# A change to a kernel

A Trainium2 kernel in raw Bass. Each change is traced through the code before it is run; then its result is given, and at the end why.

## The inputs

From the reference program:

~~~python
D_MODEL = 1024
BATCH = 1
SEQ = 256
DEPTH = 1
PLE_DIM = 256
EPS = 1e-6
SSD_HEADS = 16
SSD_HEAD_DIM = 64
SSD_INNER = SSD_HEADS * SSD_HEAD_DIM
SSD_GROUPS = 2
SSD_STATE = 64
SSD_CONV = 4
SSD_CHUNK = 128
SSD_CONV_CH = SSD_INNER + 2 * SSD_GROUPS * SSD_STATE
ATT_HEADS = 16
ATT_HEAD_DIM = 64
ATT_INNER = ATT_HEADS * ATT_HEAD_DIM
MOBA_BLOCK = 256
MOBA_TOPK = 3
MOBA_QCHUNK = 16
ROPE_THETA = 10000.0
IN_SPLITS = (SSD_INNER, SSD_CONV_CH, SSD_HEADS, ATT_INNER, ATT_INNER, ATT_INNER, D_MODEL, D_MODEL)
IN_WIDTH = 7440
N_GROUPS = 4
EXPERTS_PER_GROUP = 8
TOPK_IN_GROUP = 2
D_EXPERT = 256
CHUNK = 64
HEAD_SIZE = 64
D_RWKV = D_MODEL
N_RWKV_HEADS = D_RWKV // HEAD_SIZE
D_CONV = D_MODEL
CONV_WIDTH = 31
D_DECAY_LORA = 64
D_AAA_LORA = 64
D_GATE_LORA = 128
D_FF = 4 * D_MODEL
N_BRANCHES = 2
RMS_EPS = 1e-6
LN_EPS = 1e-5
GN_EPS = 64e-5
DECAY_OFFSET = 0.5
COL_RKV = 3 * D_RWKV
COL_GLU = 2 * D_CONV
COL_GATE = N_BRANCHES * D_MODEL
_drawn_inputs = setup_inputs
def setup_inputs(seed=0):
    out = dict(first_inputs(seed))
    for name, value in second_inputs(seed + 1).items():
        if name != "x":
            out[name + "_2"] = value
    return out
def setup_inputs(seed=0):
    import zlib
    import numpy as np
    out = dict(_drawn_inputs(seed))
    spreads = {}
    factors = {'b_router_group': 8.0,
     'b_router_expert': 3.037,
     'ple_norm_w': 5.988,
     'b_gate_2': 3.402,
     'aaa_a0_2': 4.016,
     'k_k_2': 47.617,
     'k_a_2': 3.591,
     'ln_x_g_2': 4.08,
     'ln_x_b_2': 8.0,
     'conv_b_2': 4.31,
     'conv_ln_g_2': 3.192,
     'conv_ln_b_2': 8.0,
     'norm_ff_g_2': 3.181}
    for name, (base, spread) in spreads.items():
        noise = np.random.default_rng([zlib.crc32(name.encode()), seed]).standard_normal(out[name].shape)
        drawn = base * np.exp(spread * noise) if base else spread * noise
        out[name] = __import__('jax').numpy.asarray(drawn.astype(out[name].dtype))
    for name, factor in factors.items():
        out[name] = (out[name] * factor).astype(out[name].dtype)
    return out
~~~

## The kernel

This version passes the check below. Parts that the changes do not touch are left out, as marked.

~~~python
import math
from contextlib import ExitStack
import numpy as np
import concourse.bass as bass
from concourse import mybir
F32 = mybir.dt.float32
F32R = mybir.dt.float32r
I32 = mybir.dt.int32
ALU = mybir.AluOpType
ACT = mybir.ActivationFunctionType
AX = mybir.AxisListType
ds = bass.ds
P = 128
SEQ = 256
NT = SEQ // P
D = 1024
KC = D // P
# ... lines 18 to 22 left out
TW = 512
QF = 2 * TW
RING = 4
MOE_RING = 12
PROJ_RING = 6
C_Z, C_XBC, C_DT, C_Q, C_K, C_V, C_GS, C_GA = 0, 1024, 2304, 2320, 3344, 4368, 5392, 6416
NH, DH = 16, 64
# ... lines 30 to 36 left out
Q_MOE = Q_OUT + 8
N_EXP = 32
DE = 256
Q_PLE = Q_MOE + 6 * N_EXP
Q_GATE = Q_PLE
Q_IN2 = Q_GATE + 8
# ... lines 43 to 53 left out
        at = sum(x.shape[1] for x in parts)
# ... lines 55 to 84 left out
        self.eng, self.sem, self.base, self.n = eng, sem, 0, 0
    def mark(self, ins):
        ins.then_inc(self.sem, 1)
        self.n += 1
    def settle(self):
        self.eng.wait_ge(self.sem, self.base + self.n)
    def step(self, ins):
        self.mark(ins)
        self.settle()
# ... lines 94 to 100 left out
class Again:
    def __init__(self, sem, before):
        self.sem, self.before = sem, before
    def at(self, n):
        return self.sem, self.before + n
# ... lines 106 to 119 left out
def at_turn(counts, n, i, per):
    if not per:
# ... lines 122 to 131 stand in the diff
        def sb(name, shape, dt=F32):
            return ctx.enter_context(nc.sbuf_tensor(name, shape, dt))
# ... lines 134 to 136 left out
        whi = sb("whi", [P, RING, QF], F32R)
        wlo = sb("wlo", [P, RING, QF], F32R)
        const = sb("const", [P, N_CONST])
        cols = sb("cols", [P, len(NORMS), KC])
        mul = sb("mul", [P, 3, KC])
        xres = sb("xres", [P, NT, D])
        t0h = sb("t0h", [P, KC, SEQ], F32R)
        t0l = sb("t0l", [P, KC, SEQ], F32R)
        t1h = sb("t1h", [P, 4, SEQ], F32R)
        t1l = sb("t1l", [P, 4, SEQ], F32R)
        proj_at = nc.sbuf_base
        proj = sb("proj", [P, NT, IN_W])
        WORK = 14320
# ... lines 150 to 155 stand in the diff
            return const[:, a:b]
        ident = con("ident")
        def carve(at, *shape):
            n = int(np.prod(shape))
            assert at + n <= WORK, (at, n)
            v = work[:, at:at + n]
            if len(shape) == 1:
                return v
            names = "abcd"[:len(shape)]
            return v.rearrange(f"p ({' '.join(names)}) -> p {' '.join(names)}", **dict(zip(names, shape)))
        def rounded_over(base, name, at, *shape):
            return nc.alloc_sbuf_tensor_at(name, [P, *shape], F32R, offset=base + 4 * at)
# ... lines 168 to 175 left out
        hi_ready = sem("hi_ready")
        lo_by_pool = sem("lo_by_pool")
        lo_by_dve = sem("lo_by_dve")
        quarter_done = sem("quarter_done")
        consts_loaded = sem("consts_loaded")
        x_loaded, early_ready = sem("x_loaded"), sem("early_ready")
        vec_loaded = sem("vec_loaded")
# ... lines 183 to 197 left out
        def wait_low(eng, n, i=0, per=0):
            if Q_MOE - 2 <= n < Q_PLE:
                eng.wait_ge(lo_by_dve, LOW_DONE[n] + per * i)
            else:
                eng.wait_ge(lo_by_dve if split_by_vector(n) else lo_by_pool, at_turn(LOW_DONE, n, i, per))
        def load(sp, n, pairs, i=0, per=0):
# ... lines 204 to 208 left out
        def split_high(act, n, i=0, per=0, width=QF):
            s = n % RING
            full, loaded = raw_event(n)
            act.wait_ge(full, at_turn(RAW_DONE, n, i, per) + loaded)
            wait_from(act, quarter_done, n - RING + 1 + per * i)
            nc.scalar.activation(whi[:, s, 0:width], raw_of(n)[:, 0:width], ACT.Copy).then_inc(hi_ready, 1)
# ... lines 215 to 220 left out
        def times(dst, hi, lo, wh, wl, first, last):
            nc.tensor.matmul(dst, hi, wh, start=first, stop=False)
            nc.tensor.matmul(dst, hi, wl, start=False, stop=False)
            return nc.tensor.matmul(dst, lo, wh, start=False, stop=last)
        def pair_view(buf, n, width):
            return buf[:, n % RING, 0:2 * width].rearrange("p (k n) -> p k n", k=2)
        def wide_quarter(pe, n, q, dst, hi, lo, width=TW, i=0, per=0, begun=False):
# ... lines 228 to 246 left out
        def load_square(sp, n, w, quarters=range(8), order="(k p) n -> p k n"):
            v = w.rearrange(order, k=KC)
            for j in quarters:
                c, q, m = j // 4, j % 4, n + j
                load(sp, m, [(pair_view(raw, m, TW), v[:, 2 * q:2 * q + 2, c * TW:(c + 1) * TW])])
        def square_product(pe, n, hi, lo, waits, turn=None):
            for s, v in waits:
                pe.wait_ge(s, v)
            for c in range(2):
                for q in range(4):
                    if turn is not None and c == 0:
                        pe.wait_ge(*turn.done(2 * q + 2))
                    wide_quarter(pe, n + 4 * c + q, q, bank[2 * c:2 * c + 2], hi, lo)
# ... lines 260 to 272 left out
            def done(self, chunks=KC):
                return self.low, self.chunks + chunks
# ... lines 275 to 286 left out
            def act(self, act, used, chunks=range(KC)):
                wait_from(act, quarter_done, used)
                for k in chunks:
                    if k % 2 == 0:
                        act.wait_ge(*self.written(k // 2 + 1))
                    scale = 1.0 if self.gain is None else self.gain[:, k:k + 1]
                    nc.scalar.activation(self.hi[:, k, :], self.part(k), ACT.Copy if self.gain is None else ACT.Identity,
                                         scale=scale).then_inc(self.high, 1)
# ... lines 295 to 320 left out
            def ready(self, tiles=NT):
                return self.normed, NT * self.scaled_before + tiles
            def act_table(self, act):
                nc.scalar.activation(early[:, self.before:self.before + 1],
                                     ident[:, 0:1] if self.before else early[:, 0:1], ACT.Sqrt)
            def act_squares(self, act, part, ready):
                f = slice(part * D // self.parts, (part + 1) * D // self.parts)
                for t in range(NT):
                    act.wait_ge(*ready(t))
                    at = NT * part + t
                    nc.scalar.activation(self.xn[:, t, f], self.src[:, t, f], ACT.Square,
                                         accum_out=self.stat[:, at:at + 1]).then_inc(self.squared, 1)
            def act_root(self, act):
                act.wait_ge(self.mean, self.before + 1)
                nc.scalar.activation(self.stat[:, 0:NT], self.stat[:, 0:NT], ACT.Sqrt).then_inc(self.root, 1)
            def act(self, act, ready):
                self.act_table(act)
                for part in range(self.parts):
                    self.act_squares(act, part, lambda t: ready(part, t))
                self.act_root(act)
# ... lines 341 to 351 left out
            def dve_factor(self, dve, order):
                self.dve_mean(dve, order)
                self.dve_inverse(dve, order)
            def dve_mean(self, dve, order):
                dve.wait_ge(self.squared, self.all_squared)
                if self.parts == 2:
                    order.step(nc.vector.tensor_tensor(self.stat[:, 0:NT], self.stat[:, 0:NT], self.stat[:, NT:2 * NT],
                                                       ALU.add))
                nc.vector.tensor_scalar(self.stat[:, 0:NT], self.stat[:, 0:NT], 1.0 / D, EPS,
                                        ALU.mult, ALU.add).then_inc(self.mean, 1)
            def dve_inverse(self, dve, order):
                dve.wait_ge(self.root, self.before + 1)
                order.step(nc.vector.reciprocal(self.stat[:, 0:NT], self.stat[:, 0:NT]))
        def gain(name):
            return cols[:, NORMS.index(name), :]
        def chunk_gain(name):
            return cols[:, len(BY_ROW) + BY_CHUNK.index(name), :]
        xn = carve(0, NT, D)
        stat = tiny(0, 8)
# ... lines 371 to 390 left out
        ecum = tiny(298, NT, 16)
# ... lines 392 to 397 stand in the diff
        conv_done, conv_active = sem("conv_done"), sem("conv_active")
# ... lines 399 to 422 left out
        sin_arg, sin_done = sem("sin_arg"), sem("sin_done")
# ... lines 424 to 437 left out
        def sp_block1(sp):
            v = A["x"][0].rearrange("(t p) n -> p t n", p=P)
            sp.dma_start(xres[:, :, 0:TW], v[:, :, 0:TW]).then_inc(x_loaded, 16)
            for p, j in enumerate(TILES1):
                for q in range(4):
                    n = Q_IN + 4 * p + q
                    load(sp, n, [(pair_view(raw, n, IN_TW), in_views(q, j))])
                    if n == Q_IN:
                        sp.dma_start(xres[:, :, TW:D], v[:, :, TW:D]).then_inc(vec_loaded, 16)
            load_square(sp, Q_SSD, A["w_ssd_out"][0])
            load_square(sp, Q_ATT, A["w_attn_out"][0])
            load_square(sp, Q_OUT, A["w_out"][0])
        def row(ap, n):
# ... lines 451 to 457 stand in the diff
            for j, name in enumerate(BY_CHUNK):
                v = A[name] if name == "final_norm_w" else A[name][0]
                act.dma_start(rows[50 + KC * j:50 + KC * (j + 1), :], v.rearrange("(k p) -> k p", k=KC)).then_inc(vec_loaded, 16)
            act.dma_start(rows[0:40, :], A["conv_w"][0].rearrange("w (k p) -> (w k) p", p=P)).then_inc(vec_loaded, 16)
# ... lines 462 to 468 stand in the diff
        def pool_stream(pool):
# ... lines 470 to 487 left out
            with pool.Fori(0, (Q_END - ahead) // 4) as j:
                for q in range(4):
# ... lines 490 to 496 stand in the diff
                wait_from(pe, evac_in, NT * (p - 1))
                for q in range(4):
                    if p == 0:
                        pe.wait_ge(*turn_a.done(2 * q + 2))
# ... lines 501 to 567 left out
                mm = nc.tensor.matmul(bank[6][:, 32 * t + 16:32 * t + 32], con("ones"), dA[:, t, :],
                                      start=True, stop=True)
# ... lines 570 to 619 left out
        def dve_ssd(dve, order):
# ... lines 621 to 627 left out
            for b in range(XCH // 2):
                dve.wait_ge(xbc_turned, b + 1)
                src = bank[4 + b % 4][:, :].rearrange("p (k s) -> p k s", k=2)
# ... lines 631 to 637 stand in the diff
# ... lines 638 to 985 left out
        def lay(at, *shape):
            n = int(np.prod(shape))
            assert at + n <= NT * IN_W
            v = pw[:, at:at + n]
            if len(shape) == 1:
                return v
            names = "abcd"[:len(shape)]
            return v.rearrange(f"p ({' '.join(names)}) -> p {' '.join(names)}", **dict(zip(names, shape)))
# ... lines 994 to 1018 left out
        emb = lay(6600, NT, DE)
        ple = lay(7112, NT, D)
        logit_t = carve(4096, SEQ)[0:36]
# ... lines 1022 to 1028 stand in the diff
        norm_m = RmsNorm(xres, xn, stat, 2)
        eh, el_ = rounded_over(proj_at, "eh", 0, KC, SEQ), rounded_over(proj_at, "el", 2048, KC, SEQ)
        turn_e = Turn(xres, chunk_gain("moe_norm_w"), eh, el_)
# ... lines 1032 to 1036 left out
        e2_arg, e2_done, weights_ready, combed, comb_ready, back_turned, back_ready = (
            sem(s) for s in ("e2_arg", "e2_done", "weights_ready", "combed", "comb_ready", "back_turned", "back_ready"))
# ... lines 1039 to 1046 left out
        def gu_loads(sp, n, e, q, u=0, per=0):
# ... lines 1048 to 1053 left out
        def down_load(sp, n, e, c, u=0, per=0):
# ... lines 1055 to 1089 left out
            act.dma_start(fnw, row(A["final_norm_w"], D)).then_inc(emb_loaded.sem, 16)
        inverse_ready = Again(dec_arg, 1)
        def act_router(act):
# ... lines 1093 to 1110 left out
            for t in range(NT):
                nc.scalar.activation(by_chunk(xn[:, t, :]), in_rows(xres[:, t, :]), ACT.Copy,
                                     scale=stat[:, t:t + 1]).then_inc(norm_m.normed, 1)
# ... lines 1114 to 1121 left out
        def act_ple_half(act, h):
            for t in range(NT):
                act.wait_ge(*ple_done.at(2 * h + t + 1))
                nc.scalar.copy(ple[:, t, 512 * h:512 * h + 512], bank[PLE_BANK[h][t]][:, :]).then_inc(ple_copied, 1)
        def act_gather_half(act, b):
# ... lines 1127 to 1133 stand in the diff
                                      w_emb[:, k, 512 * h:512 * h + 512], start=k == 0, stop=k == 1)
            mm.then_inc(ple_done.sem, 1)
        def pe_router(pe):
            def logits(chunks):
                for k in chunks:
                    pe.wait_ge(*turn_e.done(k + 1))
# ... lines 1140 to 1159 left out
            nc.tensor.matmul(bank[2][:, NG:2 * NG], con("ones"), one_g[:, 0, :], start=False, stop=True,
                             skip_group_check=True)
            nc.tensor.matmul(bank[2][:, 2 * NG:4 * NG], con("ones"), one_g.rearrange("p t g -> p (t g)"), start=True,
                             stop=True).then_inc(ranked, 1)
# ... lines 1164 to 1287 left out
        def act_gather(act, J, par):
            act.wait_ge(xg_raw, 2 * J + 2)
            nc.scalar.activation(t0h[:, :, par * P:(par + 1) * P], xgf, ACT.Copy).then_inc(xg_high, 1)
        def dve_gather_low(dve, J, par):
            dve.wait_ge(xg_high, J + 1)
            s = slice(par * P, (par + 1) * P)
            nc.vector.tensor_tensor(t0l[:, :, s], xgf, t0h[:, :, s].bitcast(F32), ALU.subtract).then_inc(xg_low, 1)
        def pe_experts(pe):
            pe.wait_ge(zeroed, 1)
# ... lines 1297 to 1310 stand in the diff
                for c in range(2):
                    tr = nc.tensor.transpose(bank[2][:, c * P:(c + 1) * P],
                                             hid[e_par].rearrange("p (f c) -> p f c", c=2)[:, :, c], ident)
                tr.then_inc(hid_turned, 1)
# ... lines 1315 to 1328 stand in the diff
                for q in range(4):
                    if not (isinstance(E, int) and E == N_EXP - 1):
                        gate_up(m + q, q, E + 1, 1 - b, (J + last) % 2, i, per)
# ... lines 1332 to 1347 left out
            for J in range(NG):
# ... lines 1349 to 1360 left out
                block(J, EG * J + 6, 0, n + 36)
# ... lines 1362 to 1372 stand in the diff
            for z in range(4):
# ... lines 1374 to 1418 left out
        def dve_experts(dve):
# ... lines 1420 to 1454 left out
            for J in range(NG):
# ... lines 1456 to 1463 left out
                    dve_gather_low(dve, J + 1, (J + 1) % 2)
# ... lines 1465 to 1471 stand in the diff
            eng.wait_ge(flag_ready, 1)
            return eng.value_load(flag[0:1, 0:1], min_val=0, max_val=1)
        def sp_overflow(sp):
            with sp.If(overflowing(sp) == 1):
# ... lines 1476 to 1479 left out
                with sp.Fori(0, EG) as e:
                    sp.wait_ge(ov["zeroed"], e + 1)
                    for j, name in enumerate(("w_exp_gate", "w_exp_up")):
                        v = A[name][0].rearrange("g e (p k) n -> p (g e) k n", k=KC)[:, ds(g * EG + e, 1), :, :]
                        sp.dma_start(over_gu[:, :, DE * j:DE * j + DE].unsqueeze(1), v).then_inc(ov["loaded"], 16)
                    v = A["w_exp_down"][0].rearrange("g e (p k) n -> p (g e) k n", k=2)[:, ds(g * EG + e, 1), :, :]
# ... lines 1486 to 1492 stand in the diff
# ... lines 1493 to 1511 left out
                for z in range(4):
                    t, h = z // 2, z % 2
# ... lines 1514 to 1521 stand in the diff
                    act.wait_ge(ov["up"], e + 1)
                    nc.scalar.activation(sg[0], bank[0][:, 0:DE], ACT.Silu).then_inc(ov["silu"], 1)
        def dve_overflow(dve):
# ... lines 1525 to 1546 left out
# ... lines 1547 to 1588 stand in the diff
        hT = lay(0, KC, SEQ)
        lora_lerp = lay(2048, KC, SEQ)
# ... lines 1591 to 1596 left out
        gate_bias = gates[0:1, 1, :]
# ... lines 1598 to 1600 left out
        lora_in = carve(6384, KC, SEQ)
# ... lines 1602 to 1604 left out
# ... lines 1605 to 1612 stand in the diff
# ... lines 1613 to 1616 left out
        taps2_turned = Again(taps_turned, 2)
        taps2_ready = Again(taps_ready, 2)
# ... lines 1619 to 1625 stand in the diff
# ... lines 1626 to 1631 left out
        xw_ready, lora_mid, lora_ones = (
            sem(s) for s in ("xw_ready", "lora_mid", "lora_ones"))
# ... lines 1634 to 1641 left out
# ... lines 1642 to 1648 stand in the diff
                    load(sp, n, [(pair_view(raw, n, TW), v[:, 2 * q:2 * q + 2, c * TW:(c + 1) * TW])])
            load_square(sp, Q_CONV, A["w_conv_proj_2"][0], order="(p k) n -> p k n")
# ... lines 1651 to 1665 left out
# ... lines 1666 to 1677 stand in the diff
            ld(g2, A["gate_g2_2"][0])
            ld(kk_row, row(A["k_k_2"][0], D))
# ... lines 1680 to 1687 left out
# ... lines 1688 to 1695 stand in the diff
                for q in range(4):
                    if p >= GATES2 and q == 0:
# ... lines 1698 to 1704 stand in the diff
# ... lines 1705 to 1713 left out
            def first_chunks():
                pe.wait_ge(*lora_loaded.at(N_LORA))
                for j in range(2):
                    tr = nc.tensor.transpose(bank[6][:, j * P:(j + 1) * P], rows2[:, j, :], ident)
# ... lines 1718 to 1724 stand in the diff
            pe.wait_ge(xw_ready, 2)
# ... lines 1726 to 1763 left out
# ... lines 1764 to 1773 stand in the diff
                act.dma_start(rowbuf[p % 2], row(A["mu_rkv_2"][0][(p - RKV2) * TW:(p - RKV2 + 1) * TW], TW)
# ... lines 1775 to 1794 stand in the diff
                    act.dma_start(s[1:SPREAD + 1, :, :], rkv[0:SPREAD, :, f]).then_inc(shift_loaded[p % 2], 16)
                    act.dma_start(s[SPREAD + 1:P, :, :], rkv[SPREAD:P - 1, :, f]).then_inc(shift_loaded[p % 2], 16)
                    act.dma_start(s[0:1, 1, :], rkv[P - 1:P, 0, f]).then_inc(shift_loaded[p % 2], 16)
# ... lines 1798 to 1843 left out
        def shift(dve, order, p):
# ... lines 1845 to 1854 left out
            if p < GATES2 - 2:
# ... lines 1856 to 1870 stand in the diff
            for j, c in enumerate((slice(0, 64), slice(64, P), slice(P, 2 * P))):
                order.mark(nc.vector.tensor_tensor(lora_lerp[:, :, c], lora_in[:, :, c],
# ... lines 1873 to 1878 stand in the diff
                for t in range(NT):
                    nc.vector.tensor_tensor(glu[:, t, f], glu[:, t, f], glu[:, t, g], ALU.mult).then_inc(glu_ready.sem, 1)
# ... lines 1881 to 1968 left out
                                         bias=gain("conv_ln_b_2")[:, k:k + 1]).then_inc(c_active.sem, 1)
# ... lines 1970 to 2320 left out
        def act_heads(act):
# ... lines 2322 to 2391 left out
            def first():
                copy_ar(0, 0)
                act.wait_ge(kk_squared, 1)
# ... lines 2395 to 2401 stand in the diff
                step(0, 0, tail=False)
# ... lines 2403 to 2406 left out
            def last():
# ... lines 2408 to 2642 left out
        mixed2 = Again(mixed, 4)
# ... lines 2644 to 2747 left out
        def act_out2(act):
# ... lines 2749 to 2795 left out
            for t in range(NT):
# ... lines 2797 to 2804 left out
                nc.scalar.activation(xres[:, t, 0:TW], weighed[:, t, 0:TW], ACT.Copy,
                                     scale=last_stat[:, t, 0:1]).then_inc(scaled_left.sem, 1)
        def dve_out2(dve, order):
            for c in range(2):
                dve.wait_ge(quarter_done, Q_RWKV + c + 7)
                for t in range(NT):
                    o = merged2[:, t, c * TW:(c + 1) * TW]
                    order.step(nc.vector.tensor_tensor(o, o, bank[2 * c + t][:, :], ALU.mult))
                    nc.vector.tensor_tensor(o, o, gates[:, t, D + c * TW:D + (c + 1) * TW], ALU.add).then_inc(merged2_ready.sem, 1)
            turn_o.dve(dve)
            for c in range(2):
# ... lines 2816 to 2822 stand in the diff
            nc.vector.tensor_copy(stat[:, 2:4], stat[:, 0:2]).then_inc(factor_ready.sem, 1)
# ... lines 2824 to 2928 left out
~~~

## The check

Each version is built for the chip and then run in the instruction-level simulator with its race detector on. The run must end, and the outputs must be finite and agree with the reference within bounds. A version can fail by a data race, a semaphore race, a deadlock, NaN or inf, wrong values, a read of memory that it has not written, or a refusal by the build. The simulator fills memory that was never written with NaN and refuses most reads of bytes that still belong to an earlier tile.

## Change 1, to the kernel above

~~~diff
--- before.py
+++ after.py
@@ -122,10 +122,10 @@
         return counts[n]
     span = JOB if per < JOB and JOB % per == 0 and n + JOB < Q_PLE and n >= Q_MOE - PROJ_RING else per
     return counts[n] + (counts[n + span] - counts[n]) * per // span * i
-BY_ROW = ["attn_norm_w", "moe_norm_w", "ple_norm_w", "norm_mix_g_2", "conv_ln_g_2", "conv_ln_b_2"]
-BY_CHUNK = ["ssd_norm_w", "norm_ff_g_2", "moe_norm_w"]
+BY_ROW = ["attn_norm_w", "moe_norm_w", "conv_ln_g_2", "conv_ln_b_2"]
+BY_CHUNK = ["ssd_norm_w", "norm_ff_g_2", "moe_norm_w", "ple_norm_w", "norm_mix_g_2", "final_norm_w"]
 NORMS = BY_ROW + BY_CHUNK
-TURNED = 50 + KC * len(BY_CHUNK)
+TURNED = 50 + KC * len(BY_CHUNK) + 3 * KC
 def build(nc, A, out):
     ctx = ExitStack()
     with ctx:
@@ -150,6 +150,7 @@
         work_at = nc.sbuf_base
         work = sb("work", [P, WORK])
         small = sb("small", [P, 360])
+        factors = sb("factors", [P, 16])
         bank = [ctx.enter_context(nc.psum_tensor(f"bank{b}", [P, 512], F32)) for b in range(8)]
         def con(name):
             a, b = CONST[name]
@@ -392,6 +393,7 @@
         edec = tiny(330, 16)
         acum = dif[:, 0, 0, 0:64].rearrange("p (t a h) -> p t a h", t=NT, a=2)
         rows = carve(13470, P)
+        first_rows = carve(13598, P)[0:KC]
         cum = carve(13598, NT, 2, 16)
         xbc_turned, xbc_copied = sem("xbc_turned"), sem("xbc_copied")
         taps_turned, taps_ready = sem("taps_turned"), sem("taps_ready")
@@ -451,7 +453,7 @@
             return ap.rearrange("(a n) -> a n", a=1).to_broadcast([P, n])
         def act_loads(act):
             act.dma_start(const[:, 0:P], A["const"][:, 0:P]).then_inc(consts_loaded, 16)
-            act.dma_start(rows[96:96 + KC, :], A[NORMS[0]][0].rearrange("(k p) -> k p", k=KC)).then_inc(consts_loaded, 16)
+            act.dma_start(first_rows, A[NORMS[0]][0].rearrange("(k p) -> k p", k=KC)).then_inc(consts_loaded, 16)
         def act_vectors(act):
             for j, name in enumerate(BY_ROW[1:]):
                 act.dma_start(cols[:, 1 + j, :], A[name][0].rearrange("(p k) -> p k", k=KC)).then_inc(vec_loaded, 16)
@@ -462,7 +464,8 @@
             act.dma_start(rows[40:50, :], A["conv_b"][0].rearrange("(k p) -> k p", p=P)).then_inc(vec_loaded, 16)
             for dst, name in ((dtb, "dt_bias"), (alog, "a_log"), (dsk, "d_skip")):
                 act.dma_start(dst, row(A[name][0], NH)).then_inc(vec_loaded, 16)
-            act.dma_start(mul[:, :, :], A["mu_lora_2"][0].rearrange("a (p k) -> p a k", k=KC)).then_inc(vec_loaded, 16)
+            act.dma_start(rows[TURNED - 3 * KC:TURNED, :], A["mu_lora_2"][0].rearrange("a (k p) -> (a k) p", p=P)
+                          ).then_inc(vec_loaded, 16)
             with nc.allow_non_contiguous_dma(reason="256 positions, one per partition"):
                 act.dma_start(posi[:, :], A["positions"][0].rearrange("(t p) -> p t", p=P)).then_inc(pos_loaded, 16)
         N_VEC = 16 * (len(NORMS) + 6)
@@ -490,7 +493,7 @@
                     split_low(pool, ahead + q, j, 4)
         def pe_in(pe):
             pe.wait_ge(consts_loaded, 32)
-            nc.tensor.transpose(bank[0][:, 0:KC], rows[96:96 + KC, :], ident[96:96 + KC, 96:96 + KC]).then_inc(taps_turned, 1)
+            nc.tensor.transpose(bank[0][:, 0:KC], first_rows, ident[0:KC, 0:KC]).then_inc(taps_turned, 1)
             turn_a.pe(pe, [(x_loaded, 16)], (0, 1))
             turn_a.pe(pe, [(vec_loaded, 16)], (2, 3))
             def tile(p):
@@ -631,7 +634,10 @@
                 nc.vector.tensor_copy(xbcT[:, 2 * b:2 * b + 2, PAD:PAD + SEQ], src).then_inc(xbc_copied, 1)
             dve.wait_ge(taps_turned, 2)
             order.mark(nc.vector.tensor_copy(cols[:, len(BY_ROW):len(NORMS), :].rearrange("p a k -> p (a k)"),
-                                             bank[5][:, 50:TURNED]))
+                                             bank[5][:, 50:TURNED - 3 * KC]))
+            order.step(nc.vector.tensor_copy(mul[:, :, :].rearrange("p a k -> p (a k)"), bank[5][:, TURNED - 3 * KC:TURNED]))
+            order.mark(nc.vector.tensor_tensor(chunk_gain("norm_mix_g_2"), chunk_gain("norm_mix_g_2"),
+                                               chunk_gain("final_norm_w"), ALU.mult))
             nc.vector.tensor_copy(cwT, bank[5][:, 0:50]).then_inc(taps_ready, 1)
             dve.wait_ge(xbc_copied, XCH // 2)
             dve.wait_ge(taps_ready, 2)
@@ -1022,7 +1028,7 @@
         emb_t = carve(4352, 2, SEQ)
         w_emb = lay(10184, 2, D)
         fnw = lay(9160, D)
-        sgate = lay(10184, NT, D)
+        sgate = carve(0, NT, D)
         emb_turned, emb_copied, ple_copied = (sem(s) for s in ("emb_turned", "emb_copied", "ple_copied"))
         emb_loaded = Again(pos_loaded, 16)
         ple_done = Again(z_active, NT)
@@ -1127,7 +1133,7 @@
             act.wait_ge(xg_raw, b + 1)
             ready = half_high.sem if b == 0 else xg_high
             nc.scalar.activation(t0h[:, 4 * b:4 * b + 4, 0:P], xgf[:, 4 * b:4 * b + 4, :], ACT.Copy).then_inc(ready, 1)
-        PLE_BANK = ((4, 5), (2, 1))
+        PLE_BANK = ((0, 1), (6, 7))
         def pe_ple_unit(pe, h, t):
             for k in range(2):
                 mm = nc.tensor.matmul(bank[PLE_BANK[h][t]][:, :], emb_t[:, k, t * P:(t + 1) * P],
@@ -1297,14 +1303,19 @@
             def gate_up(n, q, E, e_par, par, u, per):
                 if q == 0:
                     pe.wait_ge(hid_ready, E + 1)
-                wait_low(pe, n, u, per)
+                pe.wait_ge(hi_ready, n + 1 + per * u)
                 s = n % RING
                 wh, wl = (w[:, s, :].rearrange("p (a k n) -> p a k n", a=2, k=2) for w in (whi, wlo))
                 dst = bank[e_par][:, :].rearrange("p (a n) -> p a n", a=2)
                 r = slice(par * P, (par + 1) * P)
                 for kk in range(2):
                     k = 2 * q + kk
-                    mm = times(dst, t0h[:, k, r], t0l[:, k, r], wh[:, :, kk, :], wl[:, :, kk, :], k == 0, k == KC - 1)
+                    nc.tensor.matmul(dst, t0h[:, k, r], wh[:, :, kk, :], start=k == 0, stop=False)
+                    nc.tensor.matmul(dst, t0l[:, k, r], wh[:, :, kk, :], start=False, stop=False)
+                wait_low(pe, n, u, per)
+                for kk in range(2):
+                    k = 2 * q + kk
+                    mm = nc.tensor.matmul(dst, t0h[:, k, r], wl[:, :, kk, :], start=False, stop=k == KC - 1)
                 mm.then_inc(quarter_done, 1)
             def turn_hidden(E, e_par):
                 pe.wait_ge(hid_ready, E + 3)
@@ -1315,14 +1326,16 @@
             def down(n, c, E, e_par, u, per, first=False, last=False):
                 if c == 0:
                     pe.wait_ge(hid_low, E + 1)
-                wait_low(pe, n, u, per)
+                pe.wait_ge(hi_ready, n + 1 + per * u)
                 s = n % RING
+                hh, hl = t1h[:, 2 * e_par + c, 0:P], t1l[:, 2 * e_par + c, 0:P]
                 for h in range(2):
                     f = slice(512 * h, 512 * h + 512)
-                    hh, hl = t1h[:, 2 * e_par + c, 0:P], t1l[:, 2 * e_par + c, 0:P]
                     nc.tensor.matmul(bank[4 + h][:, :], hh, whi[:, s, f], start=first, stop=False, skip_group_check=True)
-                    nc.tensor.matmul(bank[4 + h][:, :], hh, wlo[:, s, f], start=False, stop=False, skip_group_check=True)
-                    mm = nc.tensor.matmul(bank[4 + h][:, :], hl, whi[:, s, f], start=False, stop=last,
+                    nc.tensor.matmul(bank[4 + h][:, :], hl, whi[:, s, f], start=False, stop=False, skip_group_check=True)
+                wait_low(pe, n, u, per)
+                for h in range(2):
+                    mm = nc.tensor.matmul(bank[4 + h][:, :], hh, wlo[:, s, 512 * h:512 * h + 512], start=False, stop=last,
                                           skip_group_check=True)
                 mm.then_inc(quarter_done, 1)
             def block(J, E, b, m, i=0, per=0, first=False, last=False):
@@ -1362,11 +1375,10 @@
                 if J < NG - 1:
                     pe.wait_ge(xg_low, J + 2)
                 block(J, EG * J + 7, 1, n + 42, last=True)
+            pe.wait_ge(emb_copied, 1)
+            pe_ple_unit(pe, 0, 0)
             pe_scatter(pe, NG)
-            pe.wait_ge(emb_copied, 1)
-            for h in range(2):
-                for t in range(NT):
-                    pe_ple_unit(pe, h, t)
+            pe_ple_unit(pe, 0, 1)
         def pe_scatter(pe, J):
             pe.wait_ge(ysum_ready, 2 * J)
             pe.wait_ge(xg_raw, 2 * min(J + 1, NG))
@@ -1465,7 +1477,7 @@
                 block(J, 7, 1, n + 42)
             group_done(NG - 1)
             dve_scatter(dve, NG)
-        over_gu = lay(10184, KC, 2 * DE)
+        over_gu = carve(4864, KC, 2 * DE)
         over_d = carve(2048, 2, D)
         over_hT = lay(14280, 2, P)
         def overflowing(eng):
@@ -1486,7 +1498,7 @@
                     sp.dma_start(over_d.unsqueeze(1), v).then_inc(ov["loaded"], 16)
         def pe_overflow(pe):
             with pe.If(overflowing(pe) == 1):
-                pe.wait_ge(ple_copied, 4)
+                pe.wait_ge(ple_copied, 2)
                 pe.wait_ge(x_added, 4 * NG)
                 pe_gather(NG)
                 pe.wait_ge(xg_low, JOBS)
@@ -1514,8 +1526,7 @@
                     nc.tensor.matmul(bank[(3, 6, 7, 1)[z]][:, :], back[:, NG, t, :], ysum[:, 512 * h:512 * h + 512],
                                      start=True, stop=True).then_inc(ov["scattered"], 1)
         def act_overflow(act):
-            for h in range(2):
-                act_ple_half(act, h)
+            act_ple_half(act, 0)
             with act.If(overflowing(act) == 1):
                 act_gather(act, NG, 0)
                 with act.Fori(0, EG) as e:
@@ -1547,42 +1558,71 @@
             dve.wait_ge(x_added, 4 * NG)
             nc.vector.tensor_copy(flagf, flag[:, :]).then_inc(experts_added, 1)
         experts_added = sem("experts_added")
-        norm_p = RmsNorm(xres, xn, stat)
-        turn_p = Turn(xn, gain("ple_norm_w"), t0h, t0l)
-        norm_f = RmsNorm(xres, xn, stat, 2)
+        ph, pl = rounded_over(work_at, "ph", 4864, KC, SEQ), rounded_over(work_at, "pl", 6912, KC, SEQ)
+        norm_p = RmsNorm(xres, xn, factors[:, 0:4], scales=False)
+        turn_p = Turn(xres, chunk_gain("ple_norm_w"), ph, pl)
+        norm_f = RmsNorm(xres, lay(12232, NT, D), factors[:, 4:8], 2, scales=False)
+        norm_g = RmsNorm(xres, lay(4096, NT, D), factors[:, 8:12], scales=False)
+        turn_g = Turn(xres, chunk_gain("norm_mix_g_2"), t0h, t0l)
+        in2_scale, in2_inverse = factors[:, 12:14], factors[:, 14:16]
+        p_factor, in2_factor = Again(sin_arg, 1), Again(e2_arg, 1)
+        weighed_ready, scale_row_ready = Again(weights_ready, 1), Again(comb_ready, 1)
+        scales_turned = Again(combed, 1)
         gated, gate_used = sem("gated"), sem("gate_used")
         def sp_ple(sp):
-            load_square(sp, Q_GATE, A["w_ple_gate"][0], order="(p k) n -> p k n")
+            load_square(sp, Q_GATE, A["w_ple_gate"][0])
         def pe_ple(pe):
-            turn_p.pe(pe, [norm_p.ready()])
-            square_product(pe, Q_GATE, t0h, t0l, [(ple_copied, 4)], turn_p)
+            turn_p.pe(pe, [(experts_added, 1)])
+            pe.wait_ge(ple_copied, 2)
+            for q in range(4):
+                pe.wait_ge(*turn_p.done(2 * q + 2))
+                wide_quarter(pe, Q_GATE + q, q, bank[0:2], ph, pl)
+            for q in range(4):
+                if q == 3:
+                    turn_g.pe(pe, [(gate_used, 2)], (0, 1))
+                wide_quarter(pe, Q_GATE + 4 + q, q, bank[2:4], ph, pl)
+            for t in range(NT):
+                pe_ple_unit(pe, 1, t)
         def act_ple(act):
             for q in range(2):
                 split_high(act, Q_GATE + q)
+            turn_p.act(act, 0)
+            split_high(act, Q_GATE + 2)
             norm_p.act(act, lambda part, t: (experts_added, 1))
-            turn_p.act(act, Q_PLE)
-            for q in range(2, 8):
+            for q in range(3, 6):
                 split_high(act, Q_GATE + q)
-            for h in range(2):
+            act.wait_ge(*p_factor.at(1))
+            def gate(h):
                 act.wait_ge(quarter_done, Q_GATE + 4 * h + 4)
                 for t in range(NT):
                     nc.scalar.activation(sgate[:, t, 512 * h:512 * h + 512], bank[2 * h + t][:, :],
-                                         ACT.Sigmoid).then_inc(gated, 1)
+                                         ACT.Sigmoid, scale=norm_p.stat[:, t:t + 1]).then_inc(gated, 1)
+            gate(0)
+            split_high(act, Q_GATE + 6)
+            norm_f.act_squares(act, 0, lambda t: (gate_used, t + 1))
+            split_high(act, Q_GATE + 7)
+            turn_g.act(act, 0, range(4))
+            for q in range(2):
+                split_high(act, Q_IN2 + q)
+            gate(1)
+            split_high(act, Q_IN2 + 2)
+        def dve_ple(dve, order):
+            turn_p.dve(dve)
+            norm_p.dve_mean(dve, order)
+            dve.wait_ge(norm_p.root, norm_p.before + 1)
+            nc.vector.reciprocal(norm_p.stat[:, 0:NT], norm_p.stat[:, 0:NT]).then_inc(p_factor.sem, 1)
+            dve.wait_ge(ple_copied, 2)
+            for h in range(2):
                 if h:
-                    norm_f.act_table(act)
-                norm_f.act_squares(act, h, lambda t: (gate_used, NT * h + t + 1))
-            norm_f.act_root(act)
-        def dve_ple(dve, order):
-            norm_p.dve(dve, order)
-            turn_p.dve(dve)
-            for h in range(2):
+                    turn_g.dve(dve, range(4))
                 for t in range(NT):
                     dve.wait_ge(gated, 2 * h + t + 1)
                     f = slice(512 * h, 512 * h + 512)
-                    order.step(nc.vector.tensor_tensor(sgate[:, t, f], sgate[:, t, f], ple[:, t, f], ALU.mult))
-                    nc.vector.tensor_tensor(xres[:, t, f], xres[:, t, f], sgate[:, t, f], ALU.add).then_inc(gate_used, 1)
-            dve.wait_ge(*emb_loaded.at(48))
-            norm_f.dve(dve, order, fnw)
+                    if h:
+                        dve.wait_ge(*ple_done.at(2 * h + t + 1))
+                    o = bank[PLE_BANK[h][t]][:, :]
+                    order.step(nc.vector.tensor_tensor(o, sgate[:, t, f], o if h else ple[:, t, f], ALU.mult))
+                    nc.vector.tensor_tensor(xres[:, t, f], xres[:, t, f], o, ALU.add).then_inc(gate_used, 1)
         rkv = lay(0, NT, 3 * D)
         glu = lay(6144, NT, 2 * D)
         gates = lay(10240, NT, 2 * D)
@@ -1605,8 +1645,7 @@
         rowbuf = [carve(11248 + 512 * b, TW) for b in range(2)]
         gT, g2 = lay(14592, SEQ), carve(12272, D)
         st2 = tiny(0, 16)
-        norm_g = RmsNorm(xres, xn, stat)
-        turn_g = Turn(xn, gain("norm_mix_g_2"), t0h, t0l)
+        scale_row = gates[0:1, 0, 3 * TW:4 * TW]
         row_loaded, shift_loaded = ([sem(f"{n}{b}") for b in range(2)] for n in ("row_loaded", "shift_loaded"))
         row_used = sem("row_used")
         evac2 = Again(evac_in, NT * IN_T)
@@ -1619,7 +1658,7 @@
         conv2_done = Again(conv_done, XCH)
         c_var = sem("c_var")
         c_back = Again(x_back, 2 * NT)
-        c_copied = Again(ple_copied, 4)
+        c_copied = Again(ple_copied, 2)
         c_mean = Again(y_mean, 1)
         c_squared = Again(y_squared, 2 * NT)
         c_root = Again(y_root, 1)
@@ -1642,7 +1681,7 @@
         CONV_SETS = ((0, 1, 2, 3), (4, 5, 6))
         CONV_FIRST, CONV_NEXT = (12, 8, 4), 6
         def sp_in2(sp):
-            v = A["w_in_2"][0].rearrange("(p k) n -> p k n", k=KC)
+            v = A["w_in_2"][0].rearrange("(k p) n -> p k n", k=KC)
             for p, c in enumerate(TILES2):
                 for q in range(4):
                     n = Q_IN2 + 4 * p + q
@@ -1666,12 +1705,12 @@
             load_square(sp, Q_OUT2, A["w_out_2"][0])
         RWKV_TILES = [(q, c) for q in range(4) for c in range(2)]
         def lora_loads(act):
-            act.wait_ge(*norm_f.ready())
+            act.wait_ge(quarter_done, Q_GATE + 8)
             def ld(dst, src):
                 act.dma_start(dst, src).then_inc(lora_loaded.sem, 16)
-            ld(lora_in[:, :, 0:64], A["decay_w1_2"][0].rearrange("(p k) n -> p k n", k=KC))
-            ld(lora_in[:, :, 64:P], A["aaa_a1_2"][0].rearrange("(p k) n -> p k n", k=KC))
-            ld(lora_in[:, :, P:2 * P], A["gate_g1_2"][0].rearrange("(p k) n -> p k n", k=KC))
+            ld(lora_in[:, :, 0:64], A["decay_w1_2"][0].rearrange("(k p) n -> p k n", k=KC))
+            ld(lora_in[:, :, 64:P], A["aaa_a1_2"][0].rearrange("(k p) n -> p k n", k=KC))
+            ld(lora_in[:, :, P:2 * P], A["gate_g1_2"][0].rearrange("(k p) n -> p k n", k=KC))
             for dst, w, b in ((w2, "decay_w2_2", "decay_w0_2"), (a2, "aaa_a2_2", "aaa_a0_2")):
                 ld(dst[0:64, :], A[w][0])
                 ld(dst[64:65, :], A[b])
@@ -1688,8 +1727,16 @@
         def partial(c):
             return bank[6 + c % 4 // 2][:, (c % 2) * SEQ:(c % 2) * SEQ + SEQ]
         def pe_in2(pe):
-            turn_g.pe(pe, [norm_g.ready(), (gate_used, 4)])
-            pe.wait_ge(*turn_g.done())
+            def turn_scales():
+                pe.wait_ge(*in2_factor.at(1))
+                for j in range(4):
+                    mm = nc.tensor.matmul(bank[7][0:1, j * P:(j + 1) * P], factors[:, 12 + j:13 + j], ident, start=True,
+                                          stop=True)
+                mm.then_inc(scales_turned.sem, 1)
+            def spread_scale():
+                pe.wait_ge(*scale_row_ready.at(1))
+                nc.tensor.matmul(bank[7][:, 0:SEQ], con("ones")[0:1, :], scale_row[:, 0:SEQ], start=True, stop=True
+                                 ).then_inc(scales_turned.sem, 1)
             def tile(p, between=None):
                 wait_from(pe, *evac2.at(NT * (p - 1)))
                 dst = bank[2 * (p % 2):2 * (p % 2) + 2]
@@ -1698,7 +1745,12 @@
                         pe.wait_ge(*lora_loaded.at(N_LORA))
                         f = slice((p - GATES2) * TW, (p - GATES2 + 1) * TW)
                         for t in range(NT):
-                            nc.tensor.matmul(dst[t][:, :], con("ones")[0:1, :], gate_bias[:, f], start=True, stop=False)
+                            nc.tensor.matmul(dst[t][:, :], scale_row[:, SEQ + t * P:SEQ + (t + 1) * P], gate_bias[:, f],
+                                             start=True, stop=False)
+                    if p == 0:
+                        if q == 1:
+                            turn_g.pe(pe, [(gate_used, 4)], (2, 3))
+                        pe.wait_ge(*turn_g.done(2 * q + 2))
                     wide_quarter(pe, Q_IN2 + 4 * p + q, q, dst, t0h, t0l, begun=p >= GATES2)
                     if between is not None and q == 1:
                         between()
@@ -1718,7 +1770,9 @@
                 tr.then_inc(taps2_turned.sem, 1)
                 turn_u(0)
             tile(0)
+            turn_scales()
             tile(1)
+            spread_scale()
             tile(2, first_chunks)
             tile(3)
             pe.wait_ge(*u_copied.at(2))
@@ -1764,10 +1818,13 @@
             pe_conv(pe)
             tile(13)
         def act_in2(act):
-            for q in range(4):
-                split_high(act, Q_IN2 + q)
-            norm_g.act(act, lambda part, t: norm_f.ready(t + 1))
-            turn_g.act(act, Q_IN2)
+            norm_f.act_table(act)
+            norm_f.act_squares(act, 1, lambda t: (gate_used, NT + t + 1))
+            turn_g.act(act, 0, range(4, 8))
+            split_high(act, Q_IN2 + 3)
+            norm_f.act_root(act)
+            norm_g.act_squares(act, 0, lambda t: weighed_ready.at(t + 1))
+            norm_g.act_root(act)
             lora_loads(act)
             def mu_load(p):
                 wait_from(act, row_used, p - RKV2 - 1)
@@ -1775,20 +1832,24 @@
                               ).then_inc(row_loaded[p % 2], 16)
             def evac(p):
                 act.wait_ge(quarter_done, Q_IN2 + 4 * p + 4)
+                if p == 0:
+                    act.wait_ge(*in2_factor.at(1))
                 b = 2 * (p % 2)
                 if p < RKV2:
                     f = slice((p // 2) * TW + (p % 2) * D, (p // 2) * TW + (p % 2) * D + TW)
                     for t in range(NT):
-                        nc.scalar.activation(glu[:, t, f], bank[b + t][:, :], ACT.Sigmoid if p % 2 else ACT.Copy
-                                             ).then_inc(evac2.sem, 1)
+                        nc.scalar.activation(glu[:, t, f], bank[b + t][:, :], ACT.Sigmoid if p % 2 else ACT.Copy,
+                                             scale=in2_scale[:, t:t + 1]).then_inc(evac2.sem, 1)
                 elif p >= GATES2:
                     f = slice((p - GATES2) * TW, (p - GATES2 + 1) * TW)
                     for t in range(NT):
-                        nc.scalar.activation(gates[:, t, f], bank[b + t][:, :], ACT.Sigmoid).then_inc(evac2.sem, 1)
+                        nc.scalar.activation(gates[:, t, f], bank[b + t][:, :], ACT.Sigmoid,
+                                             scale=in2_scale[:, t:t + 1]).then_inc(evac2.sem, 1)
                 else:
                     f = slice((p - RKV2) * TW, (p - RKV2 + 1) * TW)
                     for t in range(NT):
-                        nc.scalar.copy(rkv[:, t, f], bank[b + t][:, :]).then_inc(evac2.sem, 1)
+                        nc.scalar.activation(rkv[:, t, f], bank[b + t][:, :], ACT.Copy, scale=in2_scale[:, t:t + 1]
+                                             ).then_inc(evac2.sem, 1)
                     wait_from(act, shift_done, p - RKV2 - 1)
                     act.wait_ge(*evac2.at(NT * (p + 1)))
                     s = shifted[p % 2]
@@ -1856,15 +1917,26 @@
                 dve.wait_ge(shift_done, p - RKV2 + 1)
                 order.mark(nc.vector.memset(s[0:1, 0, :], 0.0))
         def dve_in2(dve, order):
-            norm_g.dve(dve, order)
-            turn_g.dve(dve)
-            dve.wait_ge(*norm_g.ready())
+            norm_f.dve_mean(dve, order)
+            turn_g.dve(dve, range(4, 8))
             dve.wait_ge(*turn_g.written())
+            dve.wait_ge(*emb_loaded.at(48))
+            for t in range(NT):
+                nc.vector.tensor_tensor(xres[:, t, :], xres[:, t, :], fnw, ALU.mult).then_inc(weighed_ready.sem, 1)
+            norm_f.dve_inverse(dve, order)
+            f_inverse, g_sum = norm_f.stat[:, 0:NT], norm_g.stat[:, 0:NT]
+            dve.wait_ge(norm_g.squared, norm_g.all_squared)
+            for _ in range(2):
+                order.step(nc.vector.tensor_tensor(g_sum, g_sum, f_inverse, ALU.mult))
+            norm_g.dve_factor(dve, order)
+            order.step(nc.vector.tensor_tensor(in2_scale, g_sum, f_inverse, ALU.mult))
+            nc.vector.reciprocal(in2_inverse, in2_scale).then_inc(in2_factor.sem, 1)
+            dve.wait_ge(gate_used, 4)
             order.mark(nc.vector.memset(uT[:, :, 0:H2], 0.0))
             for b in range(2):
                 order.mark(nc.vector.memset(shifted[b][0:1, 0, :], 0.0))
             dve.wait_ge(*turn_g.done())
-            nc.vector.tensor_tensor(hT, t0h[:, :, :].bitcast(F32), t0l[:, :, :].bitcast(F32), ALU.add).then_inc(xw_ready, 1)
+            order.mark(nc.vector.tensor_tensor(hT, t0h[:, :, :].bitcast(F32), t0l[:, :, :].bitcast(F32), ALU.add))
             for buf in (dT, aT):
                 nc.vector.memset(buf[64:65, :], 1.0).then_inc(lora_ones, 1)
             dve.wait_ge(*lora_loaded.at(N_LORA))
@@ -1873,6 +1945,11 @@
                                                    mul[:, j, :].unsqueeze(2).to_broadcast([P, KC, c.stop - c.start]), ALU.mult))
             order.settle()
             nc.vector.tensor_tensor(lora_in, lora_in, lora_lerp, ALU.subtract).then_inc(xw_ready, 1)
+            dve.wait_ge(*scales_turned.at(1))
+            nc.vector.tensor_copy(scale_row, bank[7][0:1, :]).then_inc(scale_row_ready.sem, 1)
+            dve.wait_ge(*scales_turned.at(2))
+            nc.vector.tensor_tensor(hT, hT, bank[7][:, 0:SEQ].unsqueeze(1).to_broadcast([P, KC, SEQ]), ALU.mult
+                                    ).then_inc(xw_ready, 1)
             def gate_glu(j):
                 dve.wait_ge(*evac2.at(NT * (2 * j + 2)))
                 f, g = slice(j * TW, (j + 1) * TW), slice(D + j * TW, D + (j + 1) * TW)
@@ -2395,7 +2472,8 @@
                 copy_bk(0)
                 split_high(act, Q_CONV + 3)
                 for t in range(NT):
-                    nc.scalar.activation(gates[:, t, 3 * TW:4 * TW], bank[2 + t][:, :], ACT.Sigmoid).then_inc(evac2.sem, 1)
+                    nc.scalar.activation(gates[:, t, 3 * TW:4 * TW], bank[2 + t][:, :], ACT.Sigmoid,
+                                         scale=in2_scale[:, t:t + 1]).then_inc(evac2.sem, 1)
                 for q in range(4, 8):
                     split_high(act, Q_CONV + q)
                 split_high(act, Q_RWKV)
@@ -2816,7 +2894,8 @@
                 dve.wait_ge(quarter_done, Q_OUT2 + 4 * c + 4)
                 for t in range(NT):
                     o = xres[:, t, c * TW:(c + 1) * TW]
-                    nc.vector.tensor_tensor(o, o, bank[2 * c + t][:, :], ALU.add).then_inc(mixed2.sem, 1)
+                    nc.vector.scalar_tensor_tensor(out=o, in0=o, scalar=norm_f.stat[:, t:t + 1], in1=bank[2 * c + t][:, :],
+                                                   op0=ALU.mult, op1=ALU.add).then_inc(mixed2.sem, 1)
                 if c == 0:
                     turn_f.dve(dve, range(4))
             norm_2.dve_factor(dve, order)
~~~

### Trace

1. The hunks, in order.
 - Norm lists: `ple_norm_w`, `norm_mix_g_2` and `final_norm_w` go by chunk. `TURNED` grows by 48, and `factors` [P,16] is added.
 - `first_rows` is placed at work 13598. `mu_lora_2` is loaded into `rows` and copied from bank 5 into `mul`.
 - `sgate` moves to work 0..2048, and `over_gu` to work 4864..8960. `PLE_BANK` becomes (0,1),(6,7).
 - `gate_up` and `down` start on the high weights and wait for the low ones later.
 - PLE units: half 0 is issued around the last scatter, half 1 after the gate. `ple_copied` now ends at 2.
 - `norm_p`, `norm_f` and `norm_g` no longer scale `xres`. Their factors are applied at evacuation.
 - `ph`/`pl`, `scale_row`, `turn_scales` and `spread_scale` are new. Weight orders become `(k p)`. The residual add after `Q_OUT2` becomes `scalar_tensor_tensor`.

2. Do the vector loads still match `N_VEC = 16 * (len(NORMS) + 6)`? NORMS has 4+6 = 10 names, so it is 256. The DMAs are second half of x 1, BY_ROW[1:] 3, BY_CHUNK 6, conv_w 1, conv_b 1, three head vectors and mu 1. That is 16 DMAs, or 256, which agrees.

3. Do the rows fit? The chunk gains take rows 50..97. `TURNED` = 98+24 = 122, so mu takes rows 98..121, under 128. The old first vector at rows 96..103 would collide, and it now sits at 13598..13725, after `rows` (13470..13597). Bank 5 columns 50:98 fill six rows of `cols` and columns 98:122 fill `mul`. The `order.step` settles both before the gain product reads `cols`.

4. `gate_up` flags. At q=0 the first matmul is k=0 with `start`; every later one adds. The last is k=7 with `stop`, in the low loop. High weights are covered by `pe.wait_ge(hi_ready, n + 1 + per * u)`, since the printed `split_high` increments once per quarter, and low weights by `wait_low`. `quarter_done` rides on the last low matmul, so no slot is freed early. `down` puts `start=first` on the first matmul of each of banks 4 and 5, and stops on the low ones. The sum is unchanged.

5. PLE half 0 in banks 0 and 1. Are the expert values there consumed? `down` of expert 31 waits `hid_low`, which follows the hidden value computed from the gate/up banks of 30 and 31. Unit (0,0) is issued after that. Unit (0,1) writes bank 1 after `pe_scatter(NG)`, whose banks and closing waits are left out. The overflow's scatter uses banks 3, 6, 7 and 1, but it waits for `ple_copied` 2 first. This place stays open on unseen lines. ACT copies both halves before its `If`, so overflow use of bank 0 is safe.

6. Gate product. `turn_p` writes ph at work 4864..6911 and pl at 6912..8959. `emb_t` ends at 4864 and stays alive. `turn_p.act(act, 0)` drops the wait on `quarter_done`, but its `written` waits follow PE transposes that wait `experts_added`. Whether raw ring slots share this part of work is in left-out lines. PE waits `ple_copied` 2 before banks 0:2.

7. Is there a cycle in the splits? With G = Q_GATE, ACT splits G..G+2 on counts G-3..G-1 and G+3..G+5 on counts G..G+2. PE quarters 0 and 1 need `turn_p.done`, whose ACT part was issued earlier. `gate(0)` needs G+4, and all four splits exist. G+6 needs G+3 and G+7 needs G+4. `turn_g.act` of chunks 0..3 needs PE transposes issued before quarter 7, under `(gate_used, 2)`, which DVE reaches from `gate(0)`. Q_IN2 and Q_IN2+1 need G+5 and G+6; `gate(1)` needs G+8; Q_IN2+3 needs G+8. No cycle appears.

8. DVE in PSUM. For h=0 the product goes to bank 0 or 1 after `gated` t+1, so ACT has read that bank. PE is then on banks 2 and 3. For h=1 the inputs are SBUF `sgate` and PSUM `o`: one PSUM input, fp32 output. The Trainium skill's PSUM page allows VectorE one PSUM tensor input and 4-byte writes. Banks 6 and 7 are rewritten by `turn_g.pe(pe, [(gate_used, 4)], (2, 3))` only after all four adds. Banks 0 and 1 are reused by tile 0 after PE's wait for `gate_used` 2.

9. Could half 1 overwrite banks 6 and 7 while `turn_p` values are being read? Gate quarter 3 waits `turn_p.done(8)`, before the units. It closes.

10. Memory in this phase: `w_emb` 10184..12231, norm_f scratch 12232..14279, `fnw` 9160..10183, norm_g scratch 4096..6143. These do not overlap. `sgate` shares 0..2047 with norm_p scratch, but ACT waits `p_factor`, after DVE saw `squared`. `lora_in` 6384..8431 overlaps ph/pl; `lora_loads` waits `Q_GATE + 8`. It is also behind norm_g's wait for `weighed_ready`, hence behind `gate_used` 4 and the half 1 reads of `emb_t`.

11. In-place weighting of `xres`. DVE first waits norm_f's squares and all `turn_g` transposes, then `fnw`. No old reader printed here remains. ACT squares the weighed values under `weighed_ready`. With f = 1/rms, `g_sum` is multiplied by f twice, then gets mean, epsilon, root and inverse. `in2_scale` = g·f matches the double norm, and the gain is the product of both weights.

12. Order of the shared norm semaphores: ACT does norm_f squares, `turn_g` 4..7, a split, norm_f root, norm_g squares, norm_g root. DVE does norm_f mean, turn, weighting, norm_f inverse, norm_g factor. Each wait has its producer ahead, and the counts rise in the order of construction.

13. Scale rows. Four matmuls fill bank 7, partition 0, columns 0..511: two scales, two inverses. Each has `start`, which clears bits and not data, per the skill's PSUM page, and nothing accumulates. Bank 7 is free because tile 0 quarter 3 waits `turn_g.done(8)`. DVE copies the row, and `scale_row_ready` precedes the spread into bank 7. DVE reads that at `scales_turned` 2.

14. Does `spread_scale` deadlock with lora? DVE waits `lora_loaded` first. ACT issues those DMAs after norm_g's root, before any evacuation, and needs nothing from tile 1. The glu work that `turn_u` consumes follows the hT multiply in DVE's stream. `xw_ready` still reaches 2, now once `lora_in` and scaled hT are both ready.

15. Bias. `scale_row` lies at proj 11776..12287, in the last gate tile's columns of t=0. Earlier gate tiles write other columns, and the last is evacuated after its bias matmuls complete. Inverse·bias·`in2_scale` restores the bias. The weights of w_in_2, the gate and lora all use `(k p)`, like the turned chunks and `mul`.

16. Residual. `xres` holds x·fnw; the residual add after `Q_OUT2` computes `xres`·f + bank, and `factors` 4:6 still holds f. One PSUM tensor input is used. Partial in-place results are not read as normalised by any printed line.

17. Weighing. No certain fault follows from the printed lines. The riskiest new access is the half 1 product in banks 6 and 7 against `turn_g`; `(gate_used, 4)` closes it. The open places are bank 1 after the last scatter and the 4864..8959 range of work against unseen raw slots. The forecast is a pass, with a data race the likeliest alternative.

Verdict before the run: it passes the check (chance of passing: 68 in 100).

### Result

The version passed the check. It also gave the right result on a Trainium2 chip.

## Why change 1 passed

A near version deadlocked:

~~~text
DeadlockException: Deadlock detected!
simulate(): machine quiescent with 15 timeline(s) still parked — deadlock:
  The program has branches, so an instruction said to be still to come may never run.
  Core 0: DVE is stuck at I-5664 (TensorTensor, kernel.py:2061): ple_copied (Sem177) is 6 and must be >= 8. Everything found on this core that adds to it has run; ACT I-3239 (Activation, kernel.py:2018) is the last in program order.
  Core 0: PE is stuck at I-10858 (EventSemaphore, just before kernel.py:285): y_normed (Sem156) is 4 and must be
~~~

From that version to this one (the hunks that bear on the fault; 4 others are left out):

~~~diff
--- before.py
+++ after.py
@@ -1652,5 +1659,5 @@
         c_var = sem("c_var")
         c_back = Again(x_back, 2 * NT)
-        c_copied = Again(ple_copied, 4)
+        c_copied = Again(ple_copied, 2)
         c_mean = Again(y_mean, 1)
         c_squared = Again(y_squared, 2 * NT)
~~~

`ple_copied` is counted again by a later phase, so its base must equal the increments made before that phase. Each `act_ple_half` adds NT = 2. The old `act_overflow` ran it for both values of h, which gives 4. The change leaves `act_ple_half(act, 0)` alone, and for h = 1 the Vector engine reads the product straight from `bank[PLE_BANK[h][t]]`, so no copy or increment remains. The base is therefore 2, and `c_copied = Again(ple_copied, 2)` says so.

The near version kept `Again(ple_copied, 4)`. Its message fits: `ple_copied` "is 6 and must be >= 8", with every increment found having run. That is 2 early increments plus 4 later ones, against a wait for 4 + 4; with base 2 the same wait asks for 6. The split of the 6 is inferred, since the later copies and the waiting line are left out. PE's stop on `y_normed` is likely a consequence of the stuck DVE.

The rule comes from the code: `Again.at` returns `self.before + n`. The hunks that reorder the high and low matmuls and add the Sigmoid scale change no `ple_copied` count. The passing version also gave the right result on the chip.

The trace in hindsight. The forecast was right, but no step tested the riskiest count. Step 1 notes that "`ple_copied` now ends at 2" and never carries it to `c_copied`; step 7's search for cycles covers only the splits around the gate, and step 17 names banks 6 and 7 as the riskiest place.

Step 5 is false in "ACT copies both halves before its `If`": `act_ple_half(act, 0)` copies one half, for two tiles, hence 2.

Steps 5 and 6 left bank 1 after the last scatter and the raw slots open on unseen lines; the simulator pass and the right chip result show no failure there. Steps 8, 9 and 13 assume which banks the turns use, which is left out.

To carry over. When a change removes increments from a semaphore that a later phase counts again from a fixed base, recount the increments left before that phase and compare the sum with every such base.
